# A change to a kernel

A Trainium2 kernel in raw Bass. Each change is traced through the code before it is run; then its result is given, and at the end why.

## The inputs

From the reference program:

~~~python
D_MODEL = 1024
BATCH = 1
SEQ = 512
DEPTH = 1
DEC_BATCH = 8
DEC_SEQ = 4
PAST_LEN = 2048
PAGE_SIZE = 128
HEAD_DIM = 64
N_MLSTM_HEADS = 8
N_NSA_HEADS = 8
N_KV_HEADS = 2
GQ = N_NSA_HEADS // N_KV_HEADS
MLSTM_W = N_MLSTM_HEADS * HEAD_DIM
NSA_W = N_NSA_HEADS * HEAD_DIM
MIX_WIDTH = MLSTM_W + NSA_W
KV_W = N_KV_HEADS * HEAD_DIM
MLSTM_CHUNK = 64
MLSTM_CONV = 4
CMP_BLOCK = 32
SEL_BLOCK = 64
SEL_TOPK = 16
WINDOW = 512
NSA_QBLOCK = 64
N_BUCKETS = 32
MAX_DISTANCE = 128
D_FF = 2688
FFN_CONV = 3
ALPHA = (2.0 * DEPTH) ** 0.25
BETA = (8.0 * DEPTH) ** -0.25
LN_EPS = 1e-5
IN_SIZES = (2 * MLSTM_W, MLSTM_W, MLSTM_W, N_MLSTM_HEADS, N_MLSTM_HEADS,
            NSA_W, KV_W, KV_W, KV_W, KV_W, KV_W, KV_W, 3 * N_NSA_HEADS)
IN_WIDTH = sum(IN_SIZES)
kernel_name = "hymba_mlstm_nsa_convffn_decode_step"
~~~

The reference program's inputs, by name, type and shape:

~~~text
x_prompt: float32 [1, 512, 1024]
x_sample: float32 [8, 4, 1024]
cache_nsa_kv: float32 [160, 128, 4, 2, 64]
cache_win_kv: float32 [8, 512, 2, 2, 64]
state_mlstm_c: float32 [8, 8, 64, 64]
state_mlstm_n: float32 [8, 8, 64]
state_mlstm_m: float32 [8, 8]
state_mlstm_conv: float32 [8, 3, 1024]
state_ffn_conv: float32 [8, 2, 5376]
page_table: int32 [8, 16]
w_in: float32 [1024, 3368]
b_in: float32 [3368]
mlstm_conv_w: float32 [4, 1024]
mlstm_conv_b: float32 [1024]
mlstm_norm_w: float32 [512]
nsa_pool_w: float32 [2, 32, 2]
rel_bias: float32 [32, 8]
w_out: float32 [1024, 1024]
ln1_w: float32 [1024]
ln1_b: float32 [1024]
w_up: float32 [1024, 5376]
b_up: float32 [5376]
ffn_conv_w: float32 [3, 5376]
ffn_conv_b: float32 [5376]
w_down: float32 [2688, 1024]
b_down: float32 [1024]
ln2_w: float32 [1024]
ln2_b: float32 [1024]
~~~

## The kernel

This version passes the check below. Parts that the changes do not touch are left out, as marked.

~~~python
import math
from contextlib import ExitStack
import numpy as np
import concourse.bass as bass
from concourse import mybir
F32 = mybir.dt.float32
F32R = mybir.dt.float32r
I32 = mybir.dt.int32
ALU = mybir.AluOpType
ACT = mybir.ActivationFunctionType
AX = mybir.AxisListType.X
D = 1024
# ... lines 13 to 16 left out
SG, GROUPS = 4, 2
# ... lines 18 to 29 left out
PAGES, PAST = 16, 2048
PAGE_RING = 8
QUADS = PAGES // 4
SETS = 1 + QUADS
V_RING = 4
FIRST, TAIL = 5, 21
# ... lines 36 to 50 left out
G_I, G_F, G_N = 0, 32, 64
# ... lines 52 to 63 left out
NREL = 640
# ... lines 65 to 111 left out
def decode_halves():
    for g in range(GROUPS + 1):
        for i in range(-SG, SG * QUADS):
            for h in range(2):
                if g < GROUPS or h == 1 or i == -SG:
                    yield g, i, h
    yield GROUPS + 1, -SG, 1
    yield GROUPS + 1, 1 - SG, 1
SELECTED_T = {6: 0, 8: 1, 10: 2, 12: 3, 13: 4}
def bundles_of(g, i, h):
    p, names = g - 1, []
    if h == 0:
        return [("keys", g, i)] if g < GROUPS else []
    if g < GROUPS:
        if i == 4:
            names.append(("new_scores", g))
        if (g, i) == (0, 12):
            names.append(("new_values",))
        if i in (9, 11):
            names.append(("window", g, i == 11))
    if 0 <= p < GROUPS:
        if i == -3:
            names.append(("cmp_keys", p))
        if i == -2:
            names.append(("cmp_scores", p))
        if i == 2:
            names.append(("importance", p))
        if i in SELECTED_T:
            names.append(("selected", p, SELECTED_T[i]))
    return names
def score_sets_of(g, i, h):
    if h == 1:
# ... lines 144 to 150 stand in the diff
    tail = [x for x in decode_halves() if x[0] >= GROUPS]
    out = [[] for _ in range(ZT)]
    for n, x in enumerate(body):
        t = len(body) // (TAIL - FIRST)
        out[FIRST + n // t].append(((0, 2, 3, 5, 7)[n % t], x))
    places = [(0, 1, 3, 5, 7), (0, 2, 4, 7), (4, 6), (0, 1, 3, 5, 7), (0, 2, 4, 6), (0, 2, 4)]
    order = iter(tail)
    for n, at in enumerate(places):
        out[TAIL + n] = [(k, next(order)) for k in at]
    return out
HALVES = halves_of_tiles()
VALUES_FIRST = {1: (0,), 2: (2,), 3: (4,), 5: (6,), 8: (8,), 9: (10,), 11: (12,), 12: (14,)}
VALUES_LAST = {-SG: (4,), 1: (0,), 2: (2, 6), 3: (8,), 7: (10,), 8: (12,), 9: (14,)}
def layer(nc, a):
    with ExitStack() as ctx:
        def sb(name, shape, dt=F32):
            return ctx.enter_context(nc.sbuf_tensor(name, shape, dt))
        def sem(name):
            return ctx.enter_context(nc.semaphore(name))
        def large(suffix, dt):
            return [(name + suffix, shape, dt) for name, shape in (
# ... lines 172 to 204 left out
        sm = sb("sm", [128, 72])
# ... lines 206 to 210 left out
        q4 = [ctx.enter_context(nc.psum_tensor(f"q{i}", [128, 2, 512], F32)) for i in range(4)]
        bank = [q4[i // 2][:, i % 2, :] for i in range(8)]
# ... lines 213 to 232 left out
        hm = dsc[:, 0:192].rearrange("p (n c) -> p n c", n=8)
        mc = dsc[:, 192:408].rearrange("p (n c) -> p n c", n=8)
        ohp = smem[0:32, 2700:2700 + 2 * NREL]
# ... lines 236 to 251 left out
        at_sb = ga_all[0:32, 0:256]
# ... lines 253 to 262 left out
        m0 = sm[0:32, 0:8]
        ntv = sm[:, 8:40].rearrange("p (c b) -> p c b", c=4)
# ... lines 265 to 284 left out
        rowsum, tok5 = sm[:, 40:42], sm[:, 44:49]
# ... lines 286 to 305 left out
        st = sm[:, 40:56]
        gr = sm[:, 56:64]
# ... lines 308 to 313 left out
        MIX_PIECES = [(1, slice(0, 4), slice(0, HALF))] + [(0, slice(t, t + 1), slice(0, T)) for t in range(4)] \
            + [(1, slice(0, 4), slice(HALF, T - 128)), (1, slice(0, 4), slice(T - 128, NT)), (0, slice(0, 4), slice(T, NT))]
# ... lines 316 to 342 left out
        sd_in, sd_pe, sd_dve, sd_x, sd_e, sd_at = (sem(n) for n in ("sd_in", "sd_pe", "sd_dve", "sd_x", "sd_e", "sd_at"))
        sd_end, sd_qz, sd_sc, sd_cm = (sem(n) for n in ("sd_end", "sd_qz", "sd_sc", "sd_cm"))
        sd_vx, sd_u, sd_cn = (sem(n) for n in ("sd_vx", "sd_u", "sd_cn"))
        PE_MADE = {w: n + 1 for n, w in enumerate(("sums", "spread", "ends", "scales", "scores 0", "scores 1", "weights", "carried 0",
                                                   "carried 1", "values", "heads", "normaliser"))}
        DVE_MADE = {w: n + 1 for n, w in enumerate(("differences", "maxima", "scales", "weights", "queries", "carried", "sums", "variance",
# ... lines 349 to 363 left out
        def unshifted(n):
            return (KD + 1) * n + 1
        def shifted_rows(n, m):
            return (KD + 1) * n + m + 2
        PE_STAT = {"first": 1, "mean": 2, "tokens": 3, "spread": 4}
        TOTAL_READ = 6
        ACT_STAT = {"shift": 1, "root": 2, "copied": 3}
        def pe_stat(n, what):
            return PE_STAT[what] + (0 if n == 0 else 4 if what == "first" else 5)
        def act_stat(n, what):
            if n == 1:
                return {"shift": 4, "copied": 5, "root": 6}[what]
            return ACT_STAT[what]
        pg_land = [sem(f"pg_land{i}") for i in range(PAGE_RING)]
        v_land = [sem(f"v_land{i}") for i in range(V_RING)]
        v_land2 = [xin[0], sem("v_land_b1"), xin[2], sem("v_land_b3")]
        wv_land = sem("wv_land")
        pg_used, nd_z, nd_qb, nd_pp, nd_pe = (sem(n) for n in ("pg_used", "nd_z", "nd_qb", "nd_pp", "nd_pe"))
        nd_t, nd_te, nd_s, nd_se, nd_wr, nd_ce = (sem(n) for n in ("nd_t", "nd_te", "nd_s", "nd_se", "nd_wr", "nd_ce"))
        nw_x, nw_e, nw_p, nc_x, nc_e, nc_pr, nc_p = (sem(n) for n in (
# ... lines 384 to 390 stand in the diff
            count[which] += 1
            ins.then_inc(s, 1)
            eng.wait_ge(s, count[which])
        def landed(eng, i):
            eng.wait_ge(w_land[i % RING], 16 * (i // RING + 1))
        def by_sequence(buf, n, width):
            at = buf.shape[2] - NB * width
            return buf[:, n % buf.shape[1], at:at + NB * width].rearrange("p (b t) -> p b t", b=NB)
        def bc(ap, n):
            return ap.unsqueeze(len(ap.shape)).broadcast_to(list(ap.shape) + [n])
        ITEMS = [(a["w_in"], n, 1024) for n in range(ZT)] + [(a["w_out"], n, 1024) for n in range(KD)] \
            + [(a["w_up"], n, 1024) for n in range(UP)] \
            + [(a["w_down"], n, KP * 128) for n in range(KD * DOWN_PARTS)]
        I_OUT, I_UP, I_DOWN = ZT, ZT + KD, ZT + KD + UP
        def high(eng, out, src):
            return eng.activation(out, src, ACT.Copy)
        def low(eng, out, src, hi):
            return eng.tensor_tensor(out, src, hi.bitcast(F32), ALU.subtract)
        def split_hi(act, i):
            landed(act, i)
# ... lines 411 to 433 left out
        def mix_piece(n):
            h, k, c = MIX_PIECES[n]
            k2 = slice(4 * h + k.start, 4 * h + k.stop)
            return mix_hi[h][:, k, c], mixt[:, k2, c], mixt_lo[:, k2, c]
        def mixed_high(act, n):
            hi, f, _ = mix_piece(n)
# ... lines 440 to 444 left out
        def page_rows(eng, first, step, n):
            _, ids = nc.values_load_multi_w_load_instructions(ptab[0:1, first:first + step * (n - 1) + 1:step], engines=(eng,),
# ... lines 447 to 450 left out
        BEATS = [(g, i) for g in range(GROUPS) for i in range(-SG, SG * QUADS)]
# ... lines 452 to 493 left out
        def stream_values(eng, kind, g, c):
            rows = page_rows(kind, PAGES * SG * g + c, PAGES, SG)
            home, land, _, behind = values_home(g, c)
# ... lines 497 to 504 left out
        def stream(eng, kind, part, issued, g, i, h):
            if h == 0 and g < GROUPS:
                done = ring_item(g, i, 1 if i < 0 else 3) + 1
                while issued[0] < len(BEATS):
                    gg, ii = BEATS[issued[0]]
                    if ring_item(gg, ii, 1 if ii < 0 else 3) >= done + PAGE_RING:
                        break
                    stream_keys(eng, kind, part, gg, ii)
                    issued[0] += 1
            if part == 0 and h == 1 and g < GROUPS and i == SG * QUADS - 1:
                stream_window_values(eng, g)
            if h == 1 and 1 <= g <= GROUPS:
                for c in (VALUES_FIRST if g < GROUPS else VALUES_LAST).get(i, ()):
                    stream_values(eng, kind, g - 1, c + part)
        block = ctx.enter_context(nc.Block())
        @block.sync
        def _(sp):
            def load_weights(i):
                if i >= RING:
                    sp.wait_ge(w_used, i - RING + 1)
# ... lines 525 to 531 stand in the diff
                if k == 0:
# ... lines 533 to 539 stand in the diff
            for i in range(3, RING):
                load_weights(i)
            issued = [0]
            for i in range(-SG, 0):
                stream_keys(sp, mybir.EngineType.SP, 0, 0, i)
                issued[0] += 1
            sp.wait_ge(consts, NCONST)
            for n in range(ZT):
                for _, (g, i, h) in HALVES[n]:
                    stream(sp, mybir.EngineType.SP, 0, issued, g, i, h)
                if n + RING < I_OUT:
                    load_weights(n + RING)
# ... lines 552 to 558 stand in the diff
                if n == Z_MO + 1:
                    sp.wait_ge(conv_done, 8)
                    sp.dma_start(a["out_mconv"], mc).then_inc(stored, 16)
                    sp.dma_start(a["out_m_p"], lnb[:, T - 1:T]).then_inc(stored, 16)
            sp.wait_ge(rel_out, 16 + 16 * H)
            sp.wait_ge(nd_mx, GROUPS)
            def shifted_table(first, n):
                return bass.AP(tensor=relrow, offset=127 + first, ap=[[NREL - 1, 128], [128 * NREL, H], [1, n]])
            sp.dma_start(tb[:, :, 384:512], shifted_table(384, 128)).then_inc(tb_in, 16)
            sp.dma_start(tb[:, :, 0:384], shifted_table(0, 384)).then_inc(tb_rest, 16)
            sp.wait_ge(w_used, ZT)
            for i in range(I_OUT, I_OUT + RING):
                load_weights(i)
            sp.wait_ge(ml_s, QT)
            sp.dma_start(n0, a["n0"]).then_inc(sd_in, 16)
            sp.wait_ge(ml_ce, QT)
            sp.dma_start(a["out_c_p"], carried[:, QT % 2]).then_inc(st_cp, 16)
            sp.wait_ge(sd_x, 1)
            sp.dma_start(a["out_m_s"], s32[:, 24:32]).then_inc(stored, 16)
            sp.wait_ge(np_pv, PAIRS)
# ... lines 579 to 606 left out
        def _(pool):
# ... lines 608 to 620 left out
            pool.wait_ge(consts, NCONST)
            for n in range(ZT):
                if n == TAIL + 1:
                    pool.wait_ge(nd_s, SETS * GROUPS)
                    pool.memset(qm, 0.0).then_inc(sd_qz, 1)
                for _, (g, i, h) in HALVES[n]:
# ... lines 627 to 649 left out
            pool.wait_ge(sd_pe, PE_MADE["carried 1"])
# ... lines 651 to 670 left out
            pool.wait_ge(consts, NCONST + 16)
# ... lines 672 to 678 left out
        def _(act):
# ... lines 680 to 697 left out
            def conv_rows(m):
# ... lines 699 to 705 left out
                act.activation(us[:, :, 0:3], hm[:, m, :].rearrange("p (b t) -> p b t", b=NB), ACT.Copy)
# ... lines 707 to 710 left out
            def sigmoid_rows(n):
                if n == Z_G:
                    dst, src, b = gsig[:, :], q4[n % 2][G_N:G_N + 24], vec("b_in", n, G_N, G_N + 24)
                else:
                    dst, src, b = zt[:, n, :], q4[n % 2], vec("b_in", n)
                act.activation(dst[:, 0:T].rearrange("p (c t) -> p c t", c=2), src[:, :, 0:HALF],
                               ACT.Sigmoid, bias=b)
                act.activation(dst[:, T:NT], src[:, 1, HALF:HALF + NS], ACT.Sigmoid, bias=b).then_inc(z_act, 1)
            def bundle(*name):
                act.wait_ge(nd_t, BUNDLE[name] + 1)
                return bank[5 + TURN[name] % 2]
            def keys_t(g, i):
# ... lines 723 to 725 left out
                act.activation(skt[i % SG], t, ACT.Copy).then_inc(nd_te, 1)
            def new_scores(g):
# ... lines 728 to 731 left out
                act.activation(score[:, g, PAST:SCW], t[:, 0:32], ACT.Copy)
                act.activation(sw[:, 512:544], t[:, 32:64], ACT.Copy).then_inc(nd_te, 1)
            def new_values():
                t = bundle("new_values")
                act.activation(vnt.rearrange("p k c -> p (k c)"), t[0:32, 0:256], ACT.Copy).then_inc(nd_te, 1)
            def compressed(p):
                act.wait_ge(pg_used, SG * PAGES * (p + 1))
                c = bank[4].rearrange("p (s e c) -> p s e c", s=SG, e=2)
                act.activation(craw, c[:, :, 0, :].unsqueeze(2).broadcast_to([128, SG, 2, HD]), ACT.Copy)
                act.activation(vcs, c[:, :, 1, :], ACT.Copy).then_inc(nd_ce, 1)
            def cmp_keys_t(p):
                t = bundle("cmp_keys", p)
                for g in range(NG):
                    q = slice(64 * g, 64 * g + 64)
                    for s in range(SG):
                        last = act.activation(kct[q, s].rearrange("p (u k c) -> p u k c", u=QUADS, k=4),
                                              t[q, 128 * s:128 * s + 128].rearrange("p (k g u c) -> p g u k c", k=4, g=NG,
                                                                                    u=QUADS)[:, g], ACT.Copy)
# ... lines 750 to 756 left out
            def importance_t(p):
                t = bundle("importance", p)
                act.activation(impt, t[:, 0:32], ACT.Copy).then_inc(ns_i, 1)
                act.activation(ptc, t[:, 128:256], ACT.Copy).then_inc(nd_te, 1)
# ... lines 761 to 764 left out
            def selected_t(p, k):
# ... lines 766 to 768 left out
                if k < 4:
                    act.activation(pts[k % 2], t, ACT.Copy).then_inc(nd_te, 1)
                else:
                    act.activation(ptn[:, 0, :], t[0:32, 0:128], ACT.Copy).then_inc(nd_te, 1)
            def decode_half(g, i, h):
# ... lines 774 to 778 left out
                if g < GROUPS:
# ... lines 780 to 785 left out
                    if i == 9:
                        act.activation(ptw, bundle("window", g, False), ACT.Copy).then_inc(nd_te, 1)
                    if i == 11:
                        act.activation(ptn[:, 1, :], bundle("window", g, True)[0:32, 0:128], ACT.Copy).then_inc(nd_te, 1)
                if 0 <= p < GROUPS:
# ... lines 791 to 794 left out
                    if i == -2:
                        act.activation(pc, bundle("cmp_scores", p)[:, 0:64], ACT.Copy).then_inc(nd_te, 1)
                    if i == 0:
                        cmp_exp_d(p)
                    if i == 2:
                        importance_t(p)
                    if i == 4:
                        selected_exp(p)
                    if i in SELECTED_T:
                        selected_t(p, SELECTED_T[i])
            def sample_exponents():
                act.wait_ge(sd_x, 1)
                for t in range(4):
                    act.activation(wexp[32 * t:32 * t + 32, :], gmk[:, 64 * t:64 * t + 64], ACT.Exp)
                act.wait_ge(sd_x, 2)
                x4 = s32[:, 32:64].rearrange("p (j h) -> p j h", j=4)
                for t in range(4):
                    act.activation(wiem[32 * t:32 * t + 32], x4[:, 0:4:3, 2 * t:2 * t + 2], ACT.Exp)
                act.activation(s32[:, 72:88], s32[:, 40:56], ACT.Exp).then_inc(sd_e, 1)
            for n in range(ZT):
                steps = HALVES[n + 1] if n + 1 < ZT else []
                if n + 2 < ZT:
                    split_hi(act, n + 2)
                else:
                    act.wait_ge(w_used, n + 1)
                for _, half in steps[0:1]:
                    decode_half(*half)
                if n == Z_G:
                    act.wait_ge(consts, NCONST)
                if n == Z_G or Z_MO <= n < Z_MO + 4:
                    sigmoid_rows(n)
                if Z_MQ <= n < Z_MQ + 8:
                    conv_rows(n - Z_MQ)
                for _, half in steps[1:2]:
                    decode_half(*half)
                if Z_MQ < n <= Z_MQ + 8:
                    silu(n - Z_MQ - 1)
                if n == 1:
                    act.wait_ge(g_pre, 1)
                    link(act.activation(lnb[:, :], gf, ACT.Abs))
                    link(act.activation(lnb[:, :], lnb[:, :], ACT.Exp, scale=-1.0))
                    act.activation(lnb[:, :], lnb[:, :], ACT.Ln, bias=1.0).then_inc(g_ln, 1)
                if TAIL - H <= n < TAIL:
                    act.wait_ge(rel_out, 16)
                    h = n - TAIL + H
                    act.dma_start(relrow.ap()[h], relone.ap()[h].unsqueeze(0).broadcast_to([128, NREL])).then_inc(rel_out, 16)
                if n == 4:
                    act.wait_ge(rel_sb, 1)
                    act.dma_start(relone.ap(), ohp[0:8, NREL:2 * NREL]).then_inc(rel_out, 16)
                    act.wait_ge(g_col, 1)
                    act.activation(emp[:, 0:32], gcol[:, 32:64], ACT.Exp, scale=-1.0)
                    act.activation(emp[:, 64:160], emp[:, 64:160], ACT.Exp).then_inc(g_em, 1)
                if n == 8:
# ... lines 848 to 854 stand in the diff
                n = 128 if i < QT else NS
                act.wait_ge(tok_t, 3 * i + 1)
                act.activation(tk[0:n, i, :], bank[3][0:n, :], ACT.Copy, scale=QS).then_inc(tok_k_ev, 1)
                act.wait_ge(tok_t, 3 * i + 2)
                act.activation(tkv[0:n, i, :, :].rearrange("p k c -> p (k c)"), bank[6][0:n, :],
                               ACT.Copy).then_inc(tok_k_ev, 1)
            def cmp_exp(i):
                act.wait_ge(np_cx, i + 1)
                act.activation(scp[:, :, 0:4 * i + 4], scp[:, :, 0:4 * i + 4], ACT.Exp).then_inc(np_ce, 1)
            def cmp_probs_t(i):
                act.wait_ge(np_ct, i + 1)
                if i >= 1:
                    act.wait_ge(np_o, i)
                act.activation(cpt, bank[7][:, 128:256], ACT.Copy).then_inc(np_cv, 1)
            def probs(m):
                w, slot = 128 * (m // 8) + 128, m % 3
                act.wait_ge(np_x, m + 1)
                for g in range(NG):
                    v = pb[:, slot, g, 0:w]
                    act.activation(v, v, ACT.Exp, bias=mxs[:, 4 + slot, g:g + 1],
                                   accum_out=dens[:, slot, g:g + 1]).then_inc(np_e, 1)
            def probs_t(m):
# ... lines 877 to 879 left out
                for g in range(NG):
                    act.wait_ge(np_t, NG * m + g + 1)
                    act.activation(ptb[:, m % 2, g, 0:w], bank[4 + g][:, 0:w], ACT.Copy).then_inc(np_te, 1)
            for m in range(PAIRS + LAG):
# ... lines 884 to 887 left out
                if m == 2:
                    act.wait_ge(np_kv, 1)
                    act.activation(kcp, bank[6][:, 0:16], ACT.Copy).then_inc(np_kvs, 1)
# ... lines 891 to 922 left out
            def expand(g):
# ... lines 924 to 927 left out
                for b in range(NB):
                    last = act.activation(v[:, :, b, :], wvs[:, 256 * g:256 * g + 256].rearrange("p (s e) -> p s e", s=4), ACT.Copy,
# ... lines 930 to 933 left out
            def shifted(n):
# ... lines 935 to 937 left out
                act.activation(shift[:, 0:T].rearrange("p (c t) -> p c t", c=2), q4[2][:, :, 0:HALF], ACT.Copy, scale=float(KD))
                act.activation(shift[:, T:NT], q4[2][:, 1, HALF:HALF + NS], ACT.Copy, scale=float(KD)).then_inc(ln_act, 1)
# ... lines 940 to 960 left out
            act.wait_ge(consts, NCONST + 16)
# ... lines 962 to 970 left out
            for n in range(UP):
# ... lines 972 to 974 left out
                if n == 0:
                    act.wait_ge(ln_pe, pe_stat(0, "mean"))
                    act.activation(mean[:, 0:T].rearrange("p (c t) -> p c t", c=2), q4[2][:, :, 0:HALF], ACT.Copy)
                    act.activation(mean[:, T:NT], q4[2][:, 1, HALF:HALF + NS], ACT.Copy)
                    act.wait_ge(ln_pe, pe_stat(0, "spread"))
                    act.activation(rstd[:, 0:T], bank[6], ACT.Copy)
                    act.activation(rstd[:, T:NT], bank[7][:, 0:NS], ACT.Copy).then_inc(ln_act, 1)
# ... lines 982 to 987 left out
                act.activation(us[:, :, 0:2], hf[:, n, :].rearrange("p (b t) -> p b t", b=NB), ACT.Copy)
# ... lines 989 to 1014 left out
            act.activation(mean[:, 0:T].rearrange("p (c t) -> p c t", c=2), q4[2][:, :, 0:HALF], ACT.Copy)
            act.activation(mean[:, T:NT], q4[2][:, 1, HALF:HALF + NS], ACT.Copy).then_inc(ln_act, 1)
# ... lines 1017 to 1020 left out
            for c in range(QT):
                act.activation(dg[:, 128 * c:128 * c + 128], ident, ACT.Copy, scale=tok5[:, c:c + 1])
            act.activation(dg[:, T:NT], ident[:, 128 - NS:128], ACT.Copy, scale=tok5[:, 4:5]).then_inc(ln_act, 1)
            act.wait_ge(ln_pe, pe_stat(1, "spread"))
            act.activation(rstd[:, 0:T], bank[6], ACT.Copy)
            act.activation(rstd[:, T:NT], bank[7][:, 0:NS], ACT.Copy).then_inc(ln_act, 1)
# ... lines 1027 to 1031 left out
        def _(dve):
# ... lines 1033 to 1065 left out
            def gates_in():
                dve.wait_ge(w_used, Z_G + 1)
                dve.wait_ge(gl_set, 2)
                for dst, p in ((gi, G_I), (gf, G_F)):
                    src, b = q4[Z_G % 2][p:p + 8], vec("b_in", Z_G, p, p + 8)
                    dve.tensor_scalar(dst[:, 0:T].rearrange("p (c t) -> p c t", c=2), src[:, :, 0:HALF], b, None, ALU.add)
                    last = dve.tensor_scalar(dst[:, T:NT], src[:, 1, HALF:HALF + NS], b, None, ALU.add)
# ... lines 1073 to 1100 left out
            def table_rows():
                dve.wait_ge(nd_pe, 1)
                dve.tensor_tensor(ohp[0:8, NREL:2 * NREL].rearrange("p (c n) -> p c n", c=2),
                                  ohp[0:8, NREL:2 * NREL].rearrange("p (c n) -> p c n", c=2),
# ... lines 1105 to 1113 left out
            def sample_queries():
                dve.wait_ge(nd_z, 1)
                dve.wait_ge(z_dve, 4)
                for g in range(NG):
                    p = slice(64 * g, 64 * g + 64)
# ... lines 1119 to 1133 left out
            def window_scores(g):
# ... lines 1135 to 1137 left out
                dve.tensor_tensor(sw[:, 0:512], bank[5 + TURN["scores", g, 0] % 2], biasw, ALU.add).then_inc(nd_wr, 1)
# ... lines 1139 to 1148 left out
            def past_scores(g, u):
# ... lines 1150 to 1153 left out
                n, t = 512 if u < QUADS - 1 else 384, bank[5 + TURN["scores", g, u + 1] % 2]
# ... lines 1155 to 1163 left out
            def compressed_probs(p):
# ... lines 1165 to 1170 left out
                for h in range(NG):
                    dve.tensor_scalar(pext.rearrange("p (k g u c) -> p g u k c", k=4, g=NG, u=QUADS)[:, h],
                                      pc.rearrange("p (u k c) -> p u k c", u=QUADS, k=4), st[:, 13 + h:14 + h], None,
                                      ALU.mult).then_inc(nc_p, 1)
            def select(p):
# ... lines 1176 to 1182 left out
                dve.wait_ge(nd_se, QUADS * (p + 1))
                for u in range(QUADS):
# ... lines 1185 to 1199 left out
            def to_mix(p):
                dve.wait_ge(nd_o, 2 * p + 2)
                for h in range(NG):
                    q = slice(64 * h, 64 * h + 64)
# ... lines 1204 to 1206 left out
            def decode_half(g, i, h):
                p = g - 1
                if h == 0:
# ... lines 1210 to 1213 left out
                    if 0 <= p < GROUPS and i == -4:
                        past_scores(p, QUADS - 1)
# ... lines 1216 to 1236 left out
            F_, G_, M_, MT, X1, X3, X4, XN, _, WKE, SCE = (scalars(c) for c in range(11))
            g3 = gd.rearrange("p (h s) -> p h s", h=H)
            w3 = gmk.rearrange("p (h s) -> p h s", h=H)
            def sample_differences():
                dve.wait_ge(sd_pe, PE_MADE["sums"])
# ... lines 1242 to 1245 left out
            def sample_maxima():
                dve.wait_ge(sd_pe, PE_MADE["spread"])
# ... lines 1248 to 1250 left out
                dve.tensor_tensor(M_, M_, m0, ALU.max).then_inc(sd_dve, 1)
                dve.wait_ge(sd_dve, DVE_MADE["maxima"])
                link(dve.tensor_tensor(MT, F_, M_, ALU.add))
                dve.tensor_tensor(X1, m0, M_, ALU.subtract)
                dve.tensor_scalar(XN, MT, -1.0, None, ALU.mult)
                dve.tensor_tensor(w3, w3, bc(M_, 32), ALU.subtract).then_inc(sd_x, 1)
            def sample_ends():
                dve.wait_ge(sd_pe, PE_MADE["ends"])
                dve.tensor_tensor(X3, G_, bank[7][0:32, 400:408], ALU.subtract)
                dve.tensor_tensor(X4, m0, bank[7][0:32, 400:408], ALU.subtract).then_inc(sd_x, 1)
# ... lines 1261 to 1264 left out
            def sample_scales_out():
                dve.wait_ge(sd_pe, PE_MADE["scales"])
                for c in range(2):
                    p = slice(64 * c, 64 * c + 64)
# ... lines 1269 to 1271 left out
            def sample_weights():
                dve.wait_ge(sd_pe, PE_MADE["scores 1"])
# ... lines 1274 to 1277 left out
                dve.wait_ge(sd_dve, DVE_MADE["weights"])
# ... lines 1279 to 1286 left out
            for n in range(ZT):
                steps = HALVES[n + 1] if n + 1 < ZT else []
                soon = [half for at, half in steps if at <= 2]
                for half in soon:
                    decode_half(*half)
# ... lines 1292 to 1296 left out
                if n == Z_G:
                    dve.wait_ge(consts, NCONST)
# ... lines 1299 to 1320 left out
                for _, half in steps[len(soon):]:
                    decode_half(*half)
                if n == TAIL + 1:
                    sample_weights()
                if n == TAIL + 2:
# ... lines 1326 to 1328 left out
                if n == TAIL + 4:
                    dve.wait_ge(sd_pe, PE_MADE["carried 1"])
# ... lines 1331 to 1437 left out
            for q in range(2):
                p = slice(64 * q, 64 * q + 64)
# ... lines 1440 to 1446 left out
            for m in range(PAIRS + 2):
# ... lines 1448 to 1471 left out
                if m == 9:
                    dve.wait_ge(sd_pe, PE_MADE["values"])
# ... lines 1474 to 1500 left out
                if m == 21:
                    mixed_low(dve, 0)
                if m in (23, 25):
                    out_split_lo(dve, (m - 23) // 2)
                if m == 29:
                    dve.wait_ge(m_lo, 5)
                    mixed_low(dve, 5)
            mixed(QT - 1)
            mixed_low(dve, 6)
            dve.wait_ge(sd_pe, PE_MADE["heads"])
            for t in range(4):
                last = dve.scalar_tensor_tensor(out=mixt[:, t, T:NT], in0=bank[7][:, 384 + 32 * t:416 + 32 * t],
                                                scalar=vec("norm_w", t), in1=zt[:, Z_MO + t, T:NT],
                                                op0=ALU.mult, op1=ALU.mult)
            last.then_inc(sd_end, 1)
            split_lo(dve, I_OUT + 2)
            dve.tensor_tensor(wvs.rearrange("p (h d) -> p h d", h=H), tvs.rearrange("p (h d) -> p h d", h=H),
                              bc(WKE, HD), ALU.mult).then_inc(sd_dve, 1)
            dve.wait_ge(m_lo, 7)
# ... lines 1520 to 1526 stand in the diff
            dve.tensor_tensor(n3, n3, bank[5][0:8, :].rearrange("p (h d) -> p h d", h=H), ALU.add).then_inc(sd_end, 1)
            def state_added(t):
                dve.wait_ge(sd_cm, t + 1)
                dve.wait_ge(sd_u, 2 * t + 2)
                dve.tensor_tensor(ctv[:, t, :], ctv[:, t, :], bank[6 + t % 2], ALU.add).then_inc(sd_cn, 1)
            def residual(base, m):
                t = xt[:, m, :]
                if base == 0:
                    if m == 0:
                        dve.wait_ge(xin2, 16 * KD)
                    else:
                        link(dve.scalar_tensor_tensor(out=t, in0=t, scalar=ALPHA, in1=norm_rows[0][0], op0=ALU.mult,
                                                      op1=ALU.subtract))
                else:
                    link(dve.tensor_tensor(t, raw_lo[:, m, 0:NT].bitcast(F32), raw_hi[:, m, 0:NT].bitcast(F32), ALU.add))
                    link(dve.tensor_tensor(t, t, rstd, ALU.mult))
                    link(dve.scalar_tensor_tensor(out=t, in0=mean, scalar=vec("ln1_w", m), in1=t, op0=ALU.mult,
                                                  op1=ALU.subtract))
                    link(dve.tensor_scalar(t, t, -ALPHA, var[:, m:m + 1], ALU.mult, ALU.add))
# ... lines 1546 to 1700 left out
        def _(pe):
            def project(out, first, parts, hi, lo, kt, split=None, between=(), width=NT):
                for c in range(parts):
                    i = first + c
                    pe.wait_ge(w_lo, i + 1)
                    for k in range(kt):
# ... lines 1707 to 1712 left out
                        for n, (w, x) in enumerate(((wh, hi(kk)), (wh, lo(kk)), (wl, hi(kk)))):
# ... lines 1714 to 1724 left out
            in_turn = list(TURN)
            def next_bank(*name):
                n = TURN[name]
                if n >= 2:
# ... lines 1729 to 1733 left out
                    else:
                        pe.wait_ge(nd_se, QUADS * old[1] + old[2])
# ... lines 1736 to 1757 left out
            def compress(g, i):
                u, s = i // SG, i % SG
                if i == 0 and g >= 1:
                    pe.wait_ge(nd_ce, g)
                for e in range(2):
                    for h in range(NG):
                        for k in range(4):
                            pg = pages[:, ring_item(g, i, k) % PAGE_RING, 128 * e + 64 * h:128 * e + 64 * h + 64]
                            mm = pe.matmul(bank[4][32 * k:32 * k + 32, 128 * s + 64 * e:128 * s + 64 * e + 64],
                                           wslide[:, e, h, 12 - 4 * u:44 - 4 * u], pg, start=(i == 0 and e == 0 and h == 0),
                                           stop=(u == QUADS - 1), skip_group_check=True)
                            if e == 1 and h == 1:
                                mm.then_inc(pg_used, 1)
            def scores_d(g, j):
                copied("keys", g, SG * j - 1)
                t = next_bank("scores", g, j)
                for s in range(SG):
                    mm = pe.matmul(t[ROWS * s:ROWS * s + ROWS, :], qb[:, SG * g + s, :], skt[s], start=True, stop=True)
                mm.then_inc(nd_s, 1)
# ... lines 1777 to 1840 left out
                        mm = pe.transpose(t[:, 128 * c:128 * c + 128], score[:, p, 512 * k + 128 * c:512 * k + 128 * c + 128],
                                          ident)
                else:
                    mm = pe.transpose(t[0:32, 0:128], score[:, p, PAST:SCW], ident)
                mm.then_inc(nd_t, 1)
            def outputs_selected(p, c):
                copied("selected", p, c // 4)
                home, land, count, _ = values_home(p, c)
                pe.wait_ge(land, count)
                for s in range(SG):
                    mm = output(s, pts[c // 4 % 2][:, 128 * (c % 4):128 * (c % 4) + 128], home[:, s, :])
                mm.then_inc(v_used, 1)
            def outputs_new(p):
                copied("selected", p, 4)
                for s in range(SG):
                    mm = output(s, ptn[:, 0, :], vnt[:, 0, :], stop=True)
                mm.then_inc(nd_o, 1)
            def output_t(p):
                pe.wait_ge(nd_oc, p + 1)
                pe.transpose(bank[7][:, 128:256], osb, ident).then_inc(nd_o, 1)
# ... lines 1861 to 1876 stand in the diff
                if g < GROUPS:
                    if i == 4:
                        new_scores(g)
                    if (g, i) == (0, 12):
                        new_values()
                    if i in (9, 11):
                        window_t(g, i == 11)
                if 0 <= p < GROUPS:
                    if i == -3:
                        cmp_keys_t(p)
                    if i == -2:
                        cmp_scores_d(p)
                    if i == 1:
                        outputs_window(p)
                    if i == 2:
                        importance_t(p)
                    if i == 3:
                        outputs_compressed(p)
                    if 7 <= i < 15:
                        for c in (2 * i - 14, 2 * i - 13):
# ... lines 1897 to 1905 left out
                elif n < Z_MQ:
                    pe.wait_ge(z_dve, n)
                elif n < Z_MV:
                    pe.wait_ge(z_act, n - Z_MQ + 2)
                else:
                    pe.wait_ge(z_dve, n - Z_MV + Z_MQ)
            def sample_sums():
                pe.matmul(bank[7][0:32, 392:400], k32("trib"), gcol[0:32, 80:88], start=True, stop=True).then_inc(sd_pe, 1)
            def sample_spread():
                pe.wait_ge(sd_dve, DVE_MADE["differences"])
                pe.matmul(bank[7][0:32, 64:320], ones[0:32, 0:32], gd, start=True, stop=True).then_inc(sd_pe, 1)
            def sample_ends():
                pe.wait_ge(sd_dve, DVE_MADE["maxima"])
                pe.matmul(bank[7][0:32, 400:408], k32("selend"), s32[:, 16:24], start=True, stop=True).then_inc(sd_pe, 1)
            def sample_scales():
                pe.wait_ge(sd_dve, DVE_MADE["scales"])
                pe.matmul(bank[7][:, 320:384], ones[0:32, :], gd[:, 0:64], start=True, stop=True)
                pe.matmul(bank[7][0:8, 384:392], k32("selb"), s32[:, 80:88], start=True, stop=True).then_inc(sd_pe, 1)
            def half(c):
                return slice(64 * c, 64 * c + 64)
# ... lines 1926 to 1932 stand in the diff
                    q, out = zt[half(c), Z_MQ + t, T:NT], bank[4][32 * t:32 * t + 32]
                    pe.matmul(out[:, 32 * c:32 * c + 32], q, zt[half(c), Z_MK + t, T:NT], start=True, stop=True)
                    mm = pe.matmul(out[:, 64 + 8 * c:72 + 8 * c], q, ntv[half(c), t, :], start=True, stop=True)
                mm.then_inc(sd_pe, 1)
            def sample_weights_t():
                pe.wait_ge(sd_dve, DVE_MADE["weights"])
                for c in range(2):
                    mm = pe.transpose(bank[4][0:32, 128 + 128 * c:256 + 128 * c], aa[:, 32 * c:32 * c + 32], ident)
# ... lines 1941 to 1946 stand in the diff
                for b in range(NB):
                    for t in range(4):
                        mm = pe.matmul(bank[4][32 * t:32 * t + 32, 384 + 64 * c:448 + 64 * c],
                                       qm[half(c), t].rearrange("p b x -> p (b x)")[:, 32 * b:32 * b + 32],
                                       ctv[half(c), t, HD * b:HD * b + HD], start=(b == 0), stop=(b == NB - 1),
                                       skip_group_check=True)
# ... lines 1953 to 1959 stand in the diff
                if n >= 2:
                    evicted(n - 2)
                if n == 2:
                    pe.wait_ge(consts, NCONST)
                    for c in range(2):
                        mm = pe.matmul(q4[3][0:8, c, 0:NREL // 2], relp[0:32, 128:136],
                                       ohp[:, c * NREL // 2:(c + 1) * NREL // 2], start=True, stop=True)
                    mm.then_inc(nd_pe, 1)
                    pe.matmul(bank[5], relp[:, 0:128], k128("onehot")[:, 0:512], start=True, stop=True).then_inc(nd_pe, 1)
                    pe.matmul(bank[4][:, 0:68], relp[:, 0:128], k128("onehot")[:, 512:580], start=True,
                              stop=True).then_inc(nd_pe, 1)
                def gates_turned():
                    pe.wait_ge(rel_sb, 1)
                    pe.wait_ge(g_rdy, 1)
                    for i in range(QT):
                        pe.transpose(b6[:, 8 * i:8 * i + 8], gi[:, 128 * i:128 * i + 128], ident[0:8, 0:8])
                        pe.transpose(b6[:, 32 + 8 * i:40 + 8 * i], lnb[:, 128 * i:128 * i + 128], ident[0:8, 0:8])
                        pe.transpose(b6[:, 248 + 8 * i:256 + 8 * i], gm[:, 128 * i:128 * i + 128], ident[0:8, 0:8])
                    pe.matmul(b6[:, 216:248], ones[0:8, :], ga[:, 512:544], start=True, stop=True)
                    pe.transpose(b6[0:32, 72:80], gi[:, T:NT], ident[0:8, 0:8])
# ... lines 1980 to 1994 left out
                project(q4[n % 2], n, 1, by_k(arena_hi), by_k(xt_lo), KD, x_lo if n == 0 else None,
                        [(3, gates_turned, ())] if n == 4 else
                        [(at, decode_half, half) for at, half in HALVES[n]] + SAMPLE_STEPS.get(n, []))
# ... lines 1998 to 2003 left out
            def unused_products(b, n):
                for _ in range(n):
                    pe.matmul(bank[b], xt_r[:, KD - 1, 104:232], xt_r[:, KD - 1, 232:488].unsqueeze(1).broadcast_to([128, 2, 256]), start=True, stop=True)
            COLUMNS = ((3, range(Z_MK, Z_MK + 4)), (6, (Z_CK, Z_CV, Z_SV, Z_WV)), (2, range(Z_MV, Z_MV + 4)))
            def token_columns(i, groups=(0, 1, 2)):
                n = 128 if i < QT else NS
                for x in groups:
# ... lines 2011 to 2014 left out
                    for c, t in enumerate(tiles):
                        mm = pe.transpose(bank[b][0:n, 128 * c:128 * c + 128], zt[:, t, 128 * i:128 * i + n], ident)
                    mm.then_inc(tok_t, 1)
            def cmp_keys_and_values():
# ... lines 2019 to 2021 left out
                for i in range(QT):
                    for g in range(NG):
                        p = slice(64 * g, 64 * g + 64)
# ... lines 2025 to 2044 left out
            def output(i, h, v, probs, start=False, stop=False):
                p, j = slice(64 * (h // 4), 64 * (h // 4) + 64), h % 4
# ... lines 2047 to 2085 left out
            def token_rows(c):
                return slice(128 * c, 128 * c + 128)
            def exponents(c):
# ... lines 2089 to 2094 left out
                for q in range(2):
                    p = slice(64 * q, 64 * q + 40)
                    mm = pe.matmul(bank[2 + q], gl[p, token_rows(c)], rows[p, c % 2, :], start=True, stop=True)
                mm.then_inc(ml_d, 1)
            def states(c):
# ... lines 2100 to 2106 left out
                if c >= 1:
                    pe.wait_ge(ml_ce, c)
                    for t in range(4):
                        for q in range(2):
                            p = slice(64 * q, 64 * q + 64)
# ... lines 2112 to 2114 left out
            def scores(c):
                pe.wait_ge(ml_ce, c + 1)
                for t in range(4):
                    for q in range(2):
                        p = slice(64 * q, 64 * q + 64)
# ... lines 2120 to 2129 left out
            def out_products(m, ks, c):
                cols = (slice(0, HALF), slice(HALF, NT))[c]
                out = q4[(m + 1) % 2][:, c, 0:cols.stop - cols.start]
                for k in ks:
# ... lines 2134 to 2136 left out
                    for n, (w, x) in enumerate(((wh, hi), (wh, lo), (wl, hi))):
# ... lines 2138 to 2149 left out
            for m in range(PAIRS + LAG + 1):
# ... lines 2151 to 2173 left out
                if m == 1:
                    pe.wait_ge(sd_at, 1)
# ... lines 2176 to 2191 left out
                if m == 7:
                    pe.wait_ge(np_cp, 1)
                    for t in range(4):
                        for q in range(2):
                            mm = pe.matmul(b7[32 * t:32 * t + 32, 256 + 64 * q:320 + 64 * q],
                                           at_sb[:, 128 * q + 32 * t:128 * q + 32 * t + 32],
                                           tvs[:, 128 * t + 64 * q:128 * t + 64 * q + 64], start=True, stop=True)
                    mm.then_inc(sd_pe, 1)
# ... lines 2200 to 2207 left out
            pe.transpose(bank[7][:, 384:512], num.rearrange("p c e -> p (c e)"), ident).then_inc(sd_pe, 1)
# ... lines 2209 to 2212 left out
            def state_update(h):
# ... lines 2214 to 2217 left out
                pe.matmul(bank[6 + t % 2][half(h % 2), :], tk[0:32, QT, HD * h:HD * h + HD], vexp[:, h % 4, :],
# ... lines 2219 to 2222 left out
            def token_means(src, out, first=True, last=True):
                for j, t in enumerate((0, 128, 256, 384, NT - 128)):
# ... lines 2225 to 2242 left out
            def first_tiles():
# ... lines 2244 to 2247 left out
                pe.matmul(b5[0:8, :], k32("bm"), wks, start=True, stop=True).then_inc(sd_pe, 1)
# ... lines 2249 to 2310 left out
def take(w, tiles):
    out = np.zeros(w.shape[:-1] + tiles.shape, w.dtype)
    out[..., tiles >= 0] = w[..., tiles[tiles >= 0]]
    return out
def pieces(w, kt):
    k, n, _ = w.shape
# ... lines 2317 to 2320 left out
def lay_out(i):
# ... lines 2322 to 2347 left out
    for c in range(4):
        rows = slice(32 * c, 32 * c + 32)
# ... lines 2350 to 2355 left out
    o["hm"] = g["state_mlstm_conv"].transpose(2, 0, 1).reshape(8, 128, NB * 3).transpose(1, 0, 2)
    o["hf"] = g["state_ffn_conv"].transpose(2, 0, 1).reshape(2 * FT * 128, NB * 2)[up.reshape(-1)] \
        .reshape(UP, 128, NB * 2).transpose(1, 0, 2)
    o["m0"] = np.repeat(g["state_mlstm_m"], TS, 0)
# ... lines 2360 to 2362 left out
    o["nt"] = g["state_mlstm_n"].reshape(NB, 4, 2, HD).transpose(2, 3, 1, 0).reshape(128, 4, NB)
# ... lines 2364 to 2366 left out
    o["c128"], o["c32"], o["ohp"] = constants()
# ... lines 2368 to 2371 left out
def kernel(**inputs):
# ... lines 2373 to 2376 left out
    a = {k[3:]: nc.dram_tensor(k, v.shape, mybir.dt.from_np(v.dtype), kind="ExternalInput").ap()
         for k, v in arrays.items()}
    for k, shape in OUTS.items():
        a["out_" + k] = nc.dram_tensor(f"out_{k}", shape, F32, kind="ExternalOutput").ap()
# ... lines 2381 to 2400 left out
~~~

## The check

Each version is built for the chip and then run in the instruction-level simulator with its race detector on. The run must end, and the outputs must be finite and agree with the reference within bounds. A version can fail by a data race, a semaphore race, a deadlock, NaN or inf, wrong values, a read of memory that it has not written, or a refusal by the build. The simulator fills memory that was never written with NaN and refuses most reads of bytes that still belong to an earlier tile. The race detector takes semaphore waits and drains, with what follows from them, as order. Queue order serves between TensorE's matmuls and transposes, except in the row-tile case below; on another engine it does not order a compute instruction's write after an earlier compute instruction's read, whatever the distance. It also counts as data races, when nothing orders them, two engines on one PSUM bank and 32-partition quadrant, reads included; two matmuls from different row tiles of one tiling mode into one bank and quadrant; and two Pool instructions in which different Q7 cores both read or both write the same 16 partitions, the cores being counted from each operand's start partition. A wait on an engine's compute instruction covers its earlier compute instructions. Most reads of SBUF or PSUM bytes last written under another tensor's name are refused, padding included.

## Change 1, to the kernel above

~~~diff
--- before.py
+++ after.py
@@ -144,7 +144,7 @@
         return []
     out = [("scores", g - 1, QUADS)] if i == -SG and 1 <= g <= GROUPS else []
     return out + ([("scores", g, i // SG)] if g < GROUPS and i >= 0 and i % SG == 0 else [])
-TURN = {b: n for n, b in enumerate(b for half in decode_halves() for b in score_sets_of(*half) + bundles_of(*half))}
+TURN = {b: n for n, b in enumerate(b for half in decode_halves() for b in bundles_of(*half) + score_sets_of(*half))}
 BUNDLE = {b: n for n, b in enumerate(b for half in decode_halves() for b in bundles_of(*half))}
 def halves_of_tiles():
     body = [x for x in decode_halves() if x[0] < GROUPS]
@@ -384,7 +384,7 @@
             "nw_x", "nw_e", "nw_p", "nc_x", "nc_e", "nc_pr", "nc_p"))
         ns_i, ns_x, ns_e, ns_p = (sem(n) for n in ("ns_i", "ns_x", "ns_e", "ns_p"))
         v_used, nd_o, nd_oc, nd_mx = (sem(n) for n in ("v_used", "nd_o", "nd_oc", "nd_mx"))
-        NCONST = 16 * 9
+        NCONST = 16 * 10
         count = {"dve": 0, "act": 0, "pool": 0, "pe": 0}
         def step(eng, which, ins):
             s = {"dve": dve_step, "act": act_step, "pool": pool_step, "pe": pe_step}[which]
@@ -525,7 +525,7 @@
                 w, n, width = ITEMS[i]
                 sp.dma_start(wring[:, i % RING, 0:width], w[n]).then_inc(w_land[i % RING], 16)
             def constant(dst, name):
-                sp.dma_start(dst if name in ("ohp", "hm", "m0") else dst[tuple(slice(None) for _ in dst.shape)],
+                sp.dma_start(dst if name in ("ohp", "hm", "m0", "nt") else dst[tuple(slice(None) for _ in dst.shape)],
                              a[name]).then_inc(consts, 16)
             for k in range(KD // 2):
                 sp.dma_start(xt[:, 2 * k:2 * k + 2, :], a["xt"][:, 2 * k:2 * k + 2, :]).then_inc(xin[k], 16)
@@ -533,7 +533,7 @@
                     load_weights(0)
             load_weights(1)
             for dst, name in ((c32, "c32"), (relp, "relp"), (ohp, "ohp"), (hm, "hm"), (wpad, "wpad"), (ptab, "ptab"),
-                              (sm[0:32, 0:8], "m0")):
+                              (sm[0:32, 0:8], "m0"), (ntv, "nt")):
                 constant(dst, name)
             load_weights(2)
             constant(cst, "c128")
@@ -552,7 +552,6 @@
                 if n == TAIL:
                     sp.wait_ge(nd_t, BUNDLE["selected", 0, 4] + 1)
                     sp.dma_start(ctv, a["ct"]).then_inc(sd_in, 16)
-                    sp.dma_start(ntv, a["nt"]).then_inc(sd_in, 16)
                 if n == Z_CV + 2:
                     sp.wait_ge(z_dve, Z_CV)
                     sp.dma_start(a["out_zkv"], zt[:, Z_SK:Z_SK + 6, :]).then_inc(stored, 16)
@@ -848,7 +847,7 @@
                     sample_exponents()
                 for _, half in steps[2:]:
                     decode_half(*half)
-                if n == TAIL + 2:
+                if n == TAIL + 3:
                     act.wait_ge(sd_pe, PE_MADE["weights"])
                     act.activation(at_sb, bank[4][0:32, 128:384], ACT.Copy).then_inc(sd_at, 1)
             def token_columns(i):
@@ -1520,7 +1519,7 @@
             mixed_low(dve, 7)
             dve.tensor_tensor(wks.rearrange("p (h d) -> p h d", h=H), tk[0:32, QT, :].rearrange("p (h d) -> p h d", h=H),
                               bc(WKE, HD), ALU.mult).then_inc(sd_dve, 1)
-            dve.wait_ge(sd_in, 48)
+            dve.wait_ge(sd_in, 32)
             n3 = n0.rearrange("p (h d) -> p h d", h=H)
             link(dve.tensor_tensor(n3, n3, bc(sc8[:, :], HD), ALU.mult))
             dve.wait_ge(sd_pe, PE_MADE["normaliser"])
@@ -1861,16 +1860,17 @@
             def decode_half(g, i, h):
                 p = g - 1
                 if h == 0:
-                    if g < GROUPS and i >= 0 and i % SG == 0:
-                        scores_d(g, i // SG)
-                    if i == -SG and 0 <= p < GROUPS:
-                        scores_d(p, QUADS)
                     if g < GROUPS:
                         if i < 0:
                             window_keys(g, i)
                         else:
                             page_keys(g, i)
-                            compress(g, i)
+                    if g < GROUPS and i >= 0 and i % SG == 0:
+                        scores_d(g, i // SG)
+                    if i == -SG and 0 <= p < GROUPS:
+                        scores_d(p, QUADS)
+                    if g < GROUPS and i >= 0:
+                        compress(g, i)
                     return
                 if i == -4 and p >= 1:
                     output_t(p - 1)
@@ -1926,7 +1926,6 @@
             def sample_scores(c):
                 pe.wait_ge(silu_done, 8)
                 pe.wait_ge(nd_ce, GROUPS)
-                pe.wait_ge(sd_in, 32)
                 if c == 1:
                     pe.wait_ge(sd_pe, PE_MADE["scores 0"])
                 for t in range(4):
@@ -1941,6 +1940,7 @@
                 mm.then_inc(sd_pe, 1)
             def sample_carried(c):
                 pe.wait_ge(sd_dve, DVE_MADE["queries"])
+                pe.wait_ge(sd_in, 16)
                 pe.wait_ge(sd_at, 1)
                 if c == 1:
                     pe.wait_ge(sd_pe, PE_MADE["carried 0"])
@@ -1953,7 +1953,7 @@
                 mm.then_inc(sd_pe, 1)
             SAMPLE_STEPS = {6: [(6, sample_sums, ())], 7: [(6, sample_spread, ())], 8: [(6, sample_ends, ())],
                             10: [(6, sample_scales, ())], TAIL + 1: [(3, sample_scores, (0,)), (5, sample_scores, (1,))],
-                            TAIL + 2: [(5, sample_weights_t, ())],
+                            TAIL + 3: [(1, sample_weights_t, ())],
                             TAIL + 4: [(1, sample_carried, (0,)), (5, sample_carried, (1,))]}
             b6 = bank[6]
             for n in range(ZT):
~~~

### Trace

1. The diff, hunk by hunk.
 - `TURN` lists `bundles_of` before `score_sets_of` in each half, which alters the parity that picks bank 5 or 6. `BUNDLE` is unchanged.
 - `NCONST` goes from 144 to 160.
 - `constant` takes "nt" as a ready AP, and `(ntv, "nt")` joins the constant list. This touches sm[:, 8:40].
 - The `ntv` load at tile TAIL goes, with its 16 on `sd_in`.
 - ACT's copy into `at_sb`, with `sd_at`, moves from TAIL+2 to TAIL+3.
 - DVE's `sd_in` wait goes from 48 to 32.
 - PE `decode_half` issues keys, then `scores_d`, then `compress`.
 - `sample_scores` loses its `sd_in` 32 wait. `sample_carried` gains a `sd_in` 16 wait.
 - `sample_weights_t` moves from (TAIL+2, 5) to (TAIL+3, 1).

2. TURN. For h == 0 with i = 4j, `bundles_of` gives ("keys", g, 4j) and `score_sets_of` gives ("scores", g, j). For h == 1 the score list is empty. The new order is keys, then scores, and PE now calls `page_keys` before `scores_d`. At (1,-4,0) the pair is keys(1,-4), then scores(0,4), with `window_keys` first in PE. At (2,-4,0) only scores(1,4) exists. Names and issue order agree. `BUNDLE` holds no scores, so the `nd_t` and `nd_te` targets are as before.

3. Does the swap expose skt? `scores_d(g, j)` reads skt[0..3] of the previous set, and `keys_t(g, 4j)` writes skt[0]. Before, the `nd_t` wait for keys(g,4j) covered the scores matmuls, which PE issued earlier. Now those matmuls come after that transpose, so `nd_t` no longer covers them. An `nd_s` wait inside `keys_t` would order the write. Lines 723 to 725 of `keys_t` are left out, and three lines are more than the one `bundle` call, but their content is not shown. This place stays open: a race is possible and is not proved by printed lines.

4. Can the bank rotation itself block? Take keys at turn n and scores at n+1. Scores needs turn n-1 emptied, and that turn was issued in an earlier half. The next user, n+2, needs keys(4j) copied by ACT. If that copy waits for `nd_s`, the scores matmuls ahead of it in PE's queue supply it. There is no cycle here.

5. Constants. The printed list had seven entries and now has eight, so the total rises by one DMA of 16 and 144 + 16 = 160 agrees. Later waits use `NCONST + 16` and shift with it. The shape is 32 columns split as c=4, b=8, against `o["nt"]` of (128, 4, NB) with NB = 8. `m0` is columns 0:8, `st` and `rowsum` start at column 40, and `gr` is 56:64, so the printed views do not overlap `ntv`. PE waits `consts` for NCONST at n == 2, long before `sample_scores` in TAIL+1, so `ntv` has landed by then.

6. The `sd_in` counts. The DMAs are now `ctv` at TAIL (16) and `n0` after `ml_s` (32 in total). DVE waits for 32, both in full. `sample_carried` reads ctv and waits for 16. Can `n0` supply part of those 16? SP issues `n0` after `sp.wait_ge(w_used, ZT)` and `sp.wait_ge(ml_s, QT)`, while `sample_carried` sits inside tile TAIL+4, before PE's later phases. Only `ctv` can meet the 16. `sample_scores` reads zt and ntv, not ctv, so the dropped wait leaves nothing there unguarded.

7. Where do the tail halves fall? The `g >= GROUPS` halves number 2 + 19 + 2 = 23, and `places` holds 5+4+2+5+4+3 = 23. In order:
 - TAIL: (2,-4,0), (2,-4,1), then i = -3, -2, -1.
 - TAIL+1: i = 0, 1, 2, 3.
 - TAIL+2: i = 4, 5.
 - TAIL+3: i = 6, 7, 8, 9, 10.
 - TAIL+4: i = 11 at k=0, 12 at k=2, 13 at k=4, 14 at k=6.
 - TAIL+5: i = 15, then the two g=3 halves.

8. Weights chain on PE and DVE. In TAIL+1, PE issues scores 0 at k=3 and scores 1 at k=5. DVE runs `sample_weights` at its n == TAIL+1, after the halves of TAIL+2 (i = 4, 5). PE passes through TAIL+2 and waits for DVE's "weights" at TAIL+3, k=1. By then PE has issued everything in TAIL+2, so DVE can get there. The order of `sd_pe` increments is still scores 1, weights, carried 0, carried 1. This part is live.

9. Weights chain on ACT. In ACT's loop, `steps = HALVES[n + 1]`. At n = TAIL+3 the steps are those of TAIL+4: i = 11, 12, 13, 14. ACT runs `steps[0:1]`, then `steps[1:2]`, then `steps[2:]`, and only after that
 `if n == TAIL + 3: act.wait_ge(sd_pe, PE_MADE["weights"])` and the copy that raises `sd_at`.
 In `steps[1:2]` the half is (2, 12, 1), with p = 1 and i = 12 in `SELECTED_T`, so ACT calls `selected_t(1, 3)`. The copy `act.activation(pts[k % 2], t, ...)` takes t from a bundle. The helper is `act.wait_ge(nd_t, BUNDLE[name] + 1)`; the exact call is among lines 766 to 768, but t is PE's transpose output for that bundle. `steps[2:]` then wants selected(1, 4), from i = 13.

10. When does PE issue those transposes? They belong to `decode_half(2, 12, 1)` at k=2 and `decode_half(2, 13, 1)` at k=4 of tile TAIL+4. At k=1 of that tile, PE runs `sample_carried(0)`: `pe.wait_ge(sd_at, 1)`. PE's instruction stream is in order, so k=2 is not reached while that wait stands. The cycle is:
 - PE at TAIL+4, k=1 needs `sd_at` >= 1.
 - ACT raises `sd_at` only after selected(1,3) and selected(1,4).
 - Those need `nd_t` from PE at k=2 and k=4 of TAIL+4.
 `sd_at` has no other printed incrementer before that, and `nd_t` cannot run ahead, since each bundle adds one and the targets are exact.

11. Was the old placement free of this? At n = TAIL+2 ACT ran the halves of TAIL+3 (i = 6 to 10), which PE issues before TAIL+4. `sd_at` then came from TAIL+2's transposes, before PE reached `sample_carried`. The move by one tile closes the cycle. Placement within project (lines 1714 to 1724) is hidden, but k=1 precedes k=2 whichever side of a k's matmuls a step sits.

12. Weighing. The constant load, the `sd_in` counts and the bank order hold. The skt overwrite rests on unseen waits and is only possible. The cycle between `sd_at` and `nd_t` does not depend on timing. The forecast is that the run stops with PE in `sample_carried(0)` and ACT in `selected_t(1, 3)`.

Verdict before the run: it deadlocks (chance of passing: 3 in 100).

### Result

The version deadlocked.

~~~text
DeadlockException: Deadlock detected!
simulate(): machine quiescent with 58 timeline(s) still parked — deadlock:
  core 0 I-10903: parked on SemWait { wait: SyncWait { sync_type: semaphore, id: 163, ant_name: Some("sd_at"), wait_mode: sem_ge_imm, wait_value: Some(1), wait_reg: None }, receive_overhead_ns: 29 }
  core 0 I-2192: parked on SemWait { wait: SyncWait { sync_type: semaphore, id: 250, ant_name: Some("nd_mx"), wait_mode: sem_ge_imm, wait_value: Some(2), wait_reg: None }, receive_overhead_ns: 0 }
  core 0 I-4485: parked on SemWait { wait: SyncWait { sync_type: semaphore, id: 159, ant_name: Some("sd_pe"), wait_mode: sem_ge_imm, wait_value: Some(9), wait_reg: None }, receive_overhead_ns: 35 }
[cut]
~~~

## Trying a fix

Step 10 found this fault. The message, cut after three waits, shows "sd_at" below 1, which fits `sample_carried(0)`; "sd_pe" short of 9, "carried 1", agrees. The moved ACT condition must put the copy before TAIL+4's halves; the end of TAIL+2 does so.

~~~diff
--- before.py
+++ after.py
@@ -848,5 +848,5 @@
                 for _, half in steps[2:]:
                     decode_half(*half)
-                if n == TAIL + 3:
+                if n == TAIL + 2:
                     act.wait_ge(sd_pe, PE_MADE["weights"])
                     act.activation(at_sb, bank[4][0:32, 128:384], ACT.Copy).then_inc(sd_at, 1)
~~~

ACT at TAIL+2 finishes the halves of TAIL+3, whose last one PE issues at k=7, after `sample_weights_t` at k=1. PE gets that far without `sd_at`, so the copy runs before `sample_carried(0)` needs it. No count changes. What remains is the overwrite of `skt`: the left-out lines of `keys_t` likely wait for `nd_s`. Chance of passing: 85 in 100.

The patched version passed the check.

The run confirms that the cycle is gone; the patched version was not run on a chip. The patch cures it and gives up one part of the change, the later ACT copy. "must put the copy before TAIL+4's halves" is too strict: i = 11 at k=0 precedes PE's wait, so by the printed lines a place after `steps[0:1]` would do too (not run). The `nd_s` wait in `keys_t` is a guess at left-out lines; no race showed.

## Why change 1 failed

The rule comes from the code: each engine meets its waits in program order, so a semaphore must not be raised behind a wait for work that the waiting engine issues only after its own wait. Before the change, ACT's copy stood at the end of TAIL+2, behind halves that PE issues in TAIL+3. The cycle does not depend on timing, so a chip would hang too (not run).

The trace in hindsight. The forecast was right. Step 10 decided it, on the half-to-tile map of step 7 and the ACT order of step 9; these hold. Step 9 leaned on the left-out lines of `selected_t`, and step 12's place for ACT, "ACT in `selected_t(1, 3)`", is not shown in the message, only likely. Step 3's doubt about `skt` rested on the left-out lines of `keys_t`. The patched version keeps the swapped order and passed the race detector, so the check finds no race there.

To carry over. When an instruction that raises a semaphore moves later in its engine's program, list what that engine must wait for first. Then check that whatever on the list depends on the waiting engine is issued there before that engine's own wait. An engine that decodes one tile ahead makes this easy to miss.
